# A change to a kernel

A Trainium2 kernel in raw Bass for eight cores. Each change is traced through the code before it is run; then its result is given, and at the end why.

## The inputs

From the reference program:

~~~python
D_MODEL = 1024
BATCH = 16
SEQ = 2048
DEPTH = 1
N_META = 16
POOL_WIDTH = 512
POOL_WINDOWS = (2, 4, 8, 16)
POOL_GROUP = POOL_WIDTH // len(POOL_WINDOWS)
HEAD_DIM = 64
N_HEADS = 8
N_KV_HEADS = 2
Q_PER_KV = N_HEADS // N_KV_HEADS
ATTN_WIDTH = N_HEADS * HEAD_DIM
KV_WIDTH = N_KV_HEADS * HEAD_DIM
WINDOW = 128
BLOCK = 128
ROT_DIM = HEAD_DIM // 4
ROPE_THETA = 500000.0
MIX_WIDTH = POOL_WIDTH + ATTN_WIDTH
IN_WIDTH = POOL_WIDTH + ATTN_WIDTH + 2 * KV_WIDTH
N_GROUPS = 4
EXPERTS_PER_GROUP = 4
N_EXPERTS = N_GROUPS * EXPERTS_PER_GROUP
TOP_K = 2
D_EXPERT = 256
EPS = 1e-6
NEG_INF = -1e30
kernel_name = "hymba_pool_swa_sink_hmoe"
def setup_inputs(seed: int = 0) -> dict:
    key = jax.random.key(seed)
    ks = jax.random.split(key, 20)
    f32 = jnp.float32
    n = lambda k, shape, s: jax.random.normal(k, shape, f32) * s
    return {
        "x": n(ks[0], (BATCH, SEQ, D_MODEL), 1.0),
        "meta_tokens": n(ks[1], (N_META, D_MODEL), 1.0),
        "attn_norm_gain": 1.0 + n(ks[2], (DEPTH, D_MODEL), 0.02),
        "w_in": n(ks[3], (DEPTH, D_MODEL, IN_WIDTH), D_MODEL ** -0.5),
        "w_pool": n(ks[4], (DEPTH, len(POOL_WINDOWS), POOL_GROUP, POOL_GROUP), POOL_GROUP ** -0.5),
        "pool_scale": 1.0 + n(ks[5], (DEPTH, POOL_WIDTH), 0.02),
        "q_norm_gain": 1.0 + n(ks[6], (DEPTH, HEAD_DIM), 0.02),
        "k_norm_gain": 1.0 + n(ks[7], (DEPTH, HEAD_DIM), 0.02),
        "attn_sinks": n(ks[8], (DEPTH, N_HEADS), 0.5),
        "w_out": n(ks[9], (DEPTH, MIX_WIDTH, D_MODEL), MIX_WIDTH ** -0.5),
        "ffn_norm_gain": 1.0 + n(ks[10], (DEPTH, D_MODEL), 0.02),
        "w_group_router": n(ks[11], (DEPTH, D_MODEL, N_GROUPS), D_MODEL ** -0.5),
        "w_expert_router": n(ks[12], (DEPTH, D_MODEL, N_EXPERTS), D_MODEL ** -0.5),
        "w_gate": n(ks[13], (DEPTH, N_EXPERTS, D_MODEL, D_EXPERT), D_MODEL ** -0.5),
        "w_up": n(ks[14], (DEPTH, N_EXPERTS, D_MODEL, D_EXPERT), D_MODEL ** -0.5),
        "w_down": n(ks[15], (DEPTH, N_EXPERTS, D_EXPERT, D_MODEL), D_EXPERT ** -0.5),
    }
~~~

## The kernel

This version passes the check below. Parts that the changes do not touch are left out, as marked.

~~~python
import math
import contextlib
import numpy as np
import concourse.bass as bass
import concourse.mybir as mybir
from concourse.bass_utils import run_bass_kernel_spmd
F32 = mybir.dt.float32
BF16 = mybir.dt.bfloat16
I32 = mybir.dt.int32
ALU = mybir.AluOpType
AF = mybir.ActivationFunctionType
AX = mybir.AxisListType
# ... lines 13 to 16 left out
NTT = NSEQ * SEQ // 128
TPS = SEQ // 128
NJ = 55
NC = 24
HROW = 1028
FAR = 8192.0
# ... lines 23 to 25 left out
THETA = 500000.0
# ... lines 27 to 34 stand in the diff
    nc = bass.Bass("TRN2", target_bir_lowering=False)
# ... lines 36 to 50 left out
    h1s = nc.dram_tensor("h1s", [NSEQ * SEQ, HROW], F32, kind="Internal").ap()
    wscr = nc.dram_tensor("wscr", [NE * 128, WROW], BF16, kind="Internal").ap()
    with contextlib.ExitStack() as st:
        def sb(name, shape, dt=F32):
            return st.enter_context(nc.sbuf_tensor(name, list(shape), dt))
        ident = sb("ident", [128, 128], BF16)
# ... lines 57 to 63 stand in the diff
        iota128 = sb("iota128", [128, 128], BF16)
# ... lines 65 to 70 stand in the diff
                    return s1.enter_context(nc.sbuf_tensor("p1_" + name, list(shape), dt))
                def sem(name):
                    return st.enter_context(nc.semaphore("p1_" + name))
                psum = s1.enter_context(nc.psum_tensor("p1_ps", [128, 4096], F32))
                def fb(b, lo, hi):
                    return psum[:, b * 512 + lo:b * 512 + hi]
# ... lines 77 to 99 left out
                LG = sb1("LG", [128, NTT, 20])
# ... lines 101 to 123 left out
                yt = [sb1("yt%d" % i, [128, 512], BF16) for i in range(2)]
# ... lines 125 to 135 stand in the diff
                l_stg = [sem("l_stg%d" % i) for i in range(4)]
# ... lines 137 to 143 stand in the diff
                    a_sin, a_esb, a_wpf, a_re = [
                        sem("a_" + n) for n in ("cast", "ss", "ln", "rs", "qk", "v", "u", "hl", "hs", "ed", "ep", "em",
                                                "sh", "lh", "rh", "sin", "esb", "wpf", "re")]
                d_id, d_trig, d_tab, d_negC, d_wr, d_wplT, d_wrr, d_wrm, d_mix, d_hr, d_qn, d_qkT, d_yT, d_md, d_mp, d_h1, \
                    d_rd, d_yt, d_lg, d_r, d_pro = [
                        sem("d_" + n) for n in ("id", "trig", "tab", "negC", "wr", "wplT", "wrr", "wrm", "mix", "hr", "qn", "qkT",
                                                "yT", "md", "mp", "h1", "rd", "yt", "lg", "r", "pro")]
                g_x0, g_pro, g_sq, g_rt, g_qfb, g_qfa = [sem("g_" + n) for n in ("x0", "pro", "sq", "rt", "qfb", "qfa")]
# ... lines 152 to 165 left out
                def sp(e):
                    e.dma_start(out=par[:], in_=dr["par"]).then_inc(l_par, 16)
                    for c in range(8):
                        if c >= 4:
                            e.wait_ge(a_cast, c - 3)
                        e.dma_start(out=wstg[:, c % 4, :], in_=dr["w_in"][c * 128:(c + 1) * 128, :]).then_inc(l_stg[c % 4], 16)
                        if c == 1:
                            e.dma_start(out=xt[0][:], in_=dr["xm"]).then_inc(l_xm, 16)
                        if c >= 4:
# ... lines 175 to 181 stand in the diff
                    for s in range(1, LAST + 2):
# ... lines 183 to 193 left out
                            gates(s // 8 - 2)
# ... lines 195 to 203 stand in the diff
                        if s == 2:
# ... lines 205 to 230 left out
                        if 0 <= tb < NTT:
                            first = tb % TPS == 0
# ... lines 233 to 259 left out
                        if a <= NTT:
# ... lines 261 to 264 left out
                                e.wait_ge(a_v, a)
                            e.wait_ge(l_xT[a % NXT], 16 * (a // NXT + 1))
                            if tc >= 1:
                                e.wait_ge(d_lg, tc)
                            for k in range(8):
                                e.matmul(fb(1, 0, 276), lhsT=xT[a % NXT][:, k, :], rhs=win[:, k, 1024:1300], start=(k == 0), stop=(k == 7))
                            for k in range(8):
                                ins = e.matmul(fb(0, 0, 512), lhsT=xT[a % NXT][:, k, :], rhs=win[:, k, 512:1024], start=(k == 0), stop=(k == 7))
# ... lines 273 to 289 left out
                        if 0 <= tb < NTT:
# ... lines 291 to 295 left out
                            for g in range(2):
                                for b in range(4):
                                    o_ = fb(4 + g, b * 65, b * 65 + 65)
# ... lines 299 to 304 left out
                        if 0 <= tc < NTT:
# ... lines 306 to 313 left out
                            if a <= NTT:
                                e.wait_ge(a_v, a + 1)
                            elif tc >= 1:
                                e.wait_ge(d_lg, tc)
                            for j in range(8):
                                src = mixT if j < 4 else yT
                                ins = e.matmul(fb(1, 480, 500), lhsT=src[tc % 2][:, j % 4 * 128:(j % 4 + 1) * 128], rhs=wrm[:, j, :],
                                               start=(j == 0), stop=(j == 7))
# ... lines 322 to 331 left out
                        if a <= NTT:
# ... lines 333 to 335 left out
                                e.wait_ge(a_u, a)
# ... lines 337 to 342 stand in the diff
                            e.wait_ge(l_par, 16)
                        e.wait_ge(l_stg[c % 4], 16 * (c // 4 + 1))
                        e.activation(out=win[:, c, 0:1280], in_=wstg[:, c % 4, :], func=AF.Copy, scale=ag_t[:, c:c + 1]).then_inc(a_cast, 1)
                    def scale_x(n):
# ... lines 347 to 354 left out
                        e.activation(out=rs, in_=ss, func=AF.Ln, scale=1.0 / D, bias=eps_t[:]).then_inc(a_ln, 1)
                        e.wait_ge(a_ln, n + 1)
                        e.activation(out=rs, in_=rs, func=AF.Exp, scale=-0.5).then_inc(a_rs, 1)
# ... lines 358 to 360 left out
                    e.activation(out=sinT, in_=tA, func=AF.Sin, scale=2 * math.pi).then_inc(a_sin, 1)
# ... lines 362 to 368 left out
                    for s in range(0, LAST + 2):
# ... lines 370 to 385 left out
                        if a <= NTT:
# ... lines 387 to 399 left out
                            e.activation(out=vdst, in_=fb(1, 128, 256).rearrange("p (g d) -> p g d", g=2), func=AF.Copy, scale=rs).then_inc(a_v, 1)
                        if a + 1 <= NTT:
                            scale_x(a + 1)
                        if 0 <= th < NTT:
                            ss, rs, rsx = sth[th % 3][:, 0:1], sth[th % 3][:, 1:2], AUX[:, th, 0:1]
# ... lines 405 to 407 left out
                            e.activation(out=rs, in_=ss, func=AF.Ln, scale=1.0 / D, bias=eps_t[:]).then_inc(a_lh, 1)
# ... lines 409 to 411 left out
                            e.activation(out=rsx, in_=rs, func=AF.Exp, scale=-0.5).then_inc(a_rh, 1)
                        if a <= NTT:
                            e.wait_ge(d_hr, a + 1)
# ... lines 415 to 422 stand in the diff
                            else:
                                e.wait_ge(d_r, NROUTE * b + R_D21)
                                e.activation(out=RB[:, :, 55:56], in_=RB[:, :, 54:55], func=AF.Exp).then_inc(a_re, 1)
                        if a <= NTT:
# ... lines 427 to 430 left out
                            e.activation(out=ub[:], in_=fb(2, 0, 512), func=AF.Copy, scale=stx[a % 3][:, 1:2]).then_inc(a_u, 1)
                    e.wait_ge(d_r, NROUTE * 3 + R_GEXP)
                    e.activation(out=RB[:, :, 28:32], in_=RB[:, :, 28:32], func=AF.Exp).then_inc(a_re, 1)
                    e.wait_ge(d_r, NROUTE * 3 + R_D21)
                    e.activation(out=RB[:, :, 55:56], in_=RB[:, :, 54:55], func=AF.Exp).then_inc(a_re, 1)
                def dve(e):
                    npro = [0]
                    def chain(ins):
                        npro[0] += 1
                        ins.then_inc(d_pro, 1)
                        e.wait_ge(d_pro, npro[0])
# ... lines 442 to 488 left out
                    nr = [0]
                    def rop(ins):
                        ins.then_inc(d_r, 1)
                        nr[0] += 1
                    def route(b, part):
                        g0 = 8 * b
                        L = LG[:, g0:g0 + 8, :]
                        gl = L[:, :, 0:4]
                        el = L[:, :, 4:20].rearrange("p t (g e) -> p t g e", g=4)
                        b4, b44 = [128, 8, 4], [128, 8, 4, 4]
                        def c(lo, hi):
                            return RB[:, :, lo:hi]
                        gmax, gwm, gsum, gprob = c(20, 21), c(21, 22), c(22, 23), c(23, 24)
                        goh, gexp, tmp, ig = c(24, 28), c(28, 32), c(32, 48), c(48, 52)
                        m1, m2, d21, aa = c(52, 53), c(53, 54), c(54, 55), c(55, 56)
                        oh1, msk, oh2, den = c(56, 60), c(60, 64), c(64, 68), c(68, 69)
                        om1, om2, lt, ww, tt, uu = c(69, 70), c(70, 71), c(71, 72), c(72, 74), c(74, 76), c(76, 78)
# ... lines 506 to 511 stand in the diff
                            rop(e.tensor_tensor(out=oh, in0=oh, in1=first, op=ALU.mult))
                            e.wait_ge(d_r, nr[0])
                            rop(e.tensor_reduce(out=om, in_=oh, axis=AX.X, op=ALU.max))
                            e.wait_ge(d_r, nr[0])
# ... lines 516 to 537 stand in the diff
                            e.wait_ge(d_r, nr[0])
                            rop(e.tensor_reduce(out=m1, in_=ig, axis=AX.X, op=ALU.max))
                            e.wait_ge(d_r, nr[0])
                            rop(e.tensor_tensor(out=oh1, in0=ig, in1=m1.to_broadcast(b4), op=ALU.is_ge))
                        elif part == 3:
                            only_first(oh1, om1)
                            e.wait_ge(d_r, nr[0])
                            rop(e.scalar_tensor_tensor(out=msk, in0=oh1, scalar=-1e30, in1=ig, op0=ALU.mult, op1=ALU.add))
                        elif part == 4:
                            e.wait_ge(d_r, nr[0])
                            rop(e.tensor_reduce(out=m2, in_=msk, axis=AX.X, op=ALU.max))
# ... lines 549 to 559 stand in the diff
                            e.wait_ge(d_r, nr[0])
                            rop(e.tensor_tensor(out=w1, in0=den, in1=gprob, op=ALU.mult))
                            e.wait_ge(d_r, nr[0])
                            rop(e.tensor_tensor(out=w2, in0=w1, in1=aa, op=ALU.mult))
                            e.wait_ge(d_r, nr[0])
                            rop(e.tensor_tensor(out=tt, in0=ww, in1=lt.to_broadcast([128, 8, 2]), op=ALU.mult))
                            e.wait_ge(d_r, nr[0])
                            rop(e.tensor_tensor(out=uu, in0=ww, in1=tt, op=ALU.subtract))
                            e.wait_ge(d_r, nr[0])
                            rop(e.tensor_tensor(out=AUX[:, g0:g0 + 8, 1:2], in0=c(74, 75), in1=c(77, 78), op=ALU.add))
                            rop(e.tensor_tensor(out=AUX[:, g0:g0 + 8, 2:3], in0=c(75, 76), in1=c(76, 77), op=ALU.add))
                        elif part == 6:
                            rop(e.tensor_tensor(out=mm, in0=oh1, in1=oh2, op=ALU.add))
                            e.wait_ge(d_r, nr[0])
                            for i, (one, two) in enumerate(((c(78, 79), c(79, 81)), (c(79, 80), c(80, 82)), (c(81, 82), RB[:, :, 78:82:2]))):
                                rop(e.tensor_tensor(out=p6[:, :, 2 * i:2 * i + 2], in0=one.to_broadcast([128, 8, 2]), in1=two, op=ALU.mult))
                            e.wait_ge(d_r, nr[0])
                            rop(e.tensor_tensor(out=A24[:, g0:g0 + 8, :].rearrange("p t (g c) -> p t g c", g=4),
                                                in0=goh.unsqueeze(3).to_broadcast([128, 8, 4, 6]),
                                                in1=p6.unsqueeze(2).to_broadcast([128, 8, 4, 6]), op=ALU.mult))
                        elif part == 7:
                            if b == 0:
                                e.wait_ge(g_pro, G_TAB)
# ... lines 583 to 588 stand in the diff
                            e.wait_ge(p_fold, 1)
                            e.tensor_tensor(out=wplT[:].rearrange("p (g c) -> p g c", g=4), in0=hb(4, 0, 512).rearrange("p (g c) -> p g c", g=4),
                                            in1=ps_t.unsqueeze(2).to_broadcast([128, 4, 128]), op=ALU.mult).then_inc(d_wplT, 1)
# ... lines 592 to 595 left out
                        if 0 <= tb < NTT:
# ... lines 597 to 602 left out
                            e.tensor_tensor(out=PT3, in0=PT3, in1=mask_d[:].unsqueeze(1).to_broadcast([128, 8, 128]), op=ALU.mult).then_inc(d_md, 1)
                            if tb % TPS:
                                e.wait_ge(a_ep, nprev(tb))
                                PT3 = PTp[tb % 2].rearrange("p (h t) -> p h t", h=8)
                                e.tensor_tensor(out=PT3, in0=PT3, in1=mask_p[:].unsqueeze(1).to_broadcast([128, 8, 128]), op=ALU.mult).then_inc(d_mp, 1)
# ... lines 608 to 629 left out
                        if 0 <= tc < NTT:
# ... lines 631 to 634 left out
                            e.tensor_tensor(out=h1t[tc % NH][:], in0=psum[:, 3072:4096], in1=xt[(tc + 1) % NX][:], op=ALU.add).then_inc(d_h1, 1)
# ... lines 636 to 648 left out
                        if 0 <= tc < NTT:
                            e.wait_ge(p_rt, tc + 1)
                            e.wait_ge(a_v, tc + 2)
                            e.tensor_tensor(out=LG[:, tc, :], in0=fb(1, 480, 500), in1=LG[:, tc, :], op=ALU.add).then_inc(d_lg, 1)
                        if a <= NTT:
                            e.wait_ge(a_hs, a + 1)
                            if a >= 2:
                                e.wait_ge(g_qfb, a - 1)
                                e.wait_ge(g_rt, 3 * (a - 1))
                            e.tensor_tensor(out=qn[a % 2][:], in0=qk[a % 2][:].rearrange("p (h d) -> p h d", h=10),
                                            in1=hs[a % 2][:].unsqueeze(2).to_broadcast([128, 10, 64]), op=ALU.mult).then_inc(d_qn, 1)
# ... lines 660 to 667 stand in the diff
                    ng = [0]
                    def step(ins):
# ... lines 670 to 765 left out
        def moe():
            with contextlib.ExitStack() as s1:
                def sb1(name, shape, dt=F32):
                    return s1.enter_context(nc.sbuf_tensor("moe_" + name, list(shape), dt))
                def sem(name):
                    return st.enter_context(nc.semaphore("moe_" + name))
                psum = s1.enter_context(nc.psum_tensor("moe_ps", [128, 4096], F32))
                def fb(b, lo, hi):
                    return psum[:, b * 512 + lo:b * 512 + hi]
                def hb(b, lo, hi):
                    return psum[:, b * 512:(b + 1) * 512].bitcast(BF16)[:, lo:hi]
                NROW = 6
                wpl = [[sb1("wpl%d%d" % (r, x), [128, WROW], BF16) for x in range(2)] for r in range(3)]
                hrow = [sb1("hrow%d" % i, [128, HROW]) for i in range(NROW)]
                mb = [sb1("mb%d" % i, [128, 1024], BF16) for i in range(2)]
                mT = [sb1("mT%d" % i, [128, 8, 128], BF16) for i in range(3)]
                sg = [sb1("sg%d" % i, [128, 256]) for i in range(2)]
# ... lines 783 to 832 stand in the diff
                        e.indirect_dma_start(out=hrow[j % NROW][:, :], out_offset=None, in_=h1s,
                                             in_offset=bass.IndirectOffsetOnAxis(ap=tok[:, turn_of[j]:turn_of[j] + 1], axis=0),
                                             bounds_check=last_row, oob_is_err=False).then_inc(l_row[j % NROW], 16)
# ... lines 836 to 840 left out
                    def weights(j):
                        if j >= 3:
                            e.wait_ge(p_dn, 2 * (j - 2))
                        t = turn_of[j]
                        for x in range(2):
# ... lines 846 to 856 stand in the diff
                        if j >= 1:
# ... lines 858 to 860 left out
                        if j + NROW - 1 < NJ:
                            gather(j + NROW - 1)
                    scatter(NJ - 1)
# ... lines 864 to 889 stand in the diff
                            e.wait_ge(d_mb, j + 1)
# ... lines 891 to 947 left out
                def act(e):
# ... lines 949 to 953 left out
                    def turned(j, x):
                        e.wait_ge(p_th, 2 * j + x + 1)
# ... lines 956 to 961 stand in the diff
                        if j < NJ:
                            silu(j, 0)
# ... lines 964 to 1022 stand in the diff
                    e.tensor_copy(out=tok[:], in_=tokf[:]).then_inc(d_tok, 1)
                    def norm(j):
                        e.wait_ge(l_row[j % NROW], 16 * (j // NROW + 1))
# ... lines 1026 to 1028 left out
                        e.scalar_tensor_tensor(out=mb[j % 2][:], in0=h[:, 0:1024], scalar=h[:, 1024:1025], in1=fgb[:],
                                               op0=ALU.mult, op1=ALU.mult).then_inc(d_mb, 1)
# ... lines 1031 to 1035 left out
                    def hidden(j, x):
# ... lines 1037 to 1039 left out
                        e.scalar_tensor_tensor(out=hid[x][:], in0=sg[x][:], scalar=hrow[j % NROW][:, 1025 + x:1026 + x], in1=fb(2 + x, 256, 512),
                                               op0=ALU.mult, op1=ALU.mult).then_inc(d_hid, 1)
                    def add(j):
# ... lines 1043 to 1132 left out
    return np.concatenate(outs, axis=0)
~~~

## The check

Each version is built for the chip and then run in the instruction-level simulator with its race detector on. The run must end, and the outputs must be finite and agree with the reference within bounds. A version can fail by a data race, a semaphore race, a deadlock, NaN or inf, wrong values, a read of memory that it has not written, or a refusal by the build. The simulator fills memory that was never written with NaN and refuses most reads of bytes that still belong to an earlier tile.

## Change 1, to the kernel above

~~~diff
--- before.py
+++ after.py
@@ -27,8 +27,9 @@
 INV_FREQ = [1.0 / (THETA ** (i / 8.0)) for i in range(8)]
 LAST = NTT + 3
 NX, NXT, NH = 7, 4, 3
-NROUTE = 45
-R_GEXP, R_D21, R_GATES = 4, 20, 32
+NROUTE = 46
+R_GEXP, R_D21, R_GATES = 8, 19, 33
+R_LAST_A24, R_LAST_GATES = 3 * 46 + 27, 3 * 46 + 38
 def nprev(t):
     return t - t // TPS
 def build_nc():
@@ -57,7 +58,7 @@
         tri = sb("tri", [128, 128], BF16)
         ones128 = sb("ones128", [128, 128], BF16)
         A24 = sb("A24", [128, NTT, NC], BF16)
-        Acum = sb("Acum", [128, NTT + 1, NC], BF16)
+        Acum = sb("Acum", [128, NTT - 7, NC], BF16)
         AUX = sb("AUX", [128, NTT, 4])
         fgb = sb("fgb", [128, 1024])
         iota55 = sb("iota55", [128, NJ])
@@ -65,6 +66,13 @@
         i128 = sb("i128", [128, NTT])
         pcol = sb("pcol", [128, 1])
         steps = sb("steps", [128, 2, NC], BF16)
+        spare = sb("spare", [128, 5120])
+        lo1 = spare[:].bitcast(BF16)[:, 0:4096].rearrange("p (i q) -> p i q", i=NTT)
+        hi0 = sb("hi0", [128, NTT])
+        baseb = sb("baseb", [128, NC], BF16)
+        widx = sb("widx", [128, 2, NJ], I32)
+        run_first = (0, 19, 37)
+        o_aux = st.enter_context(nc.semaphore("o_aux"))
         def phase1():
             with contextlib.ExitStack() as s1:
                 def sb1(name, shape, dt=F32):
@@ -125,11 +133,25 @@
                 yT = [sb1("yT%d" % i, [128, 512], BF16) for i in range(2)]
                 mixT = [sb1("mixT%d" % i, [128, 512], BF16) for i in range(2)]
                 h1t = [sb1("h1t%d" % i, [128, 1024]) for i in range(NH)]
-                wstg = sb1("wstg", [128, 4, 1280])
+                wstg = spare[:].rearrange("p (a b) -> p a b", a=4)
+                small = sb1("small", [128, 8])
+                smalli = sb1("smalli", [128, 1], I32)
+                dcol = sb1("dcol", [128, 2])
+                ntb = sb1("ntb", [128, 1], BF16)
+                ntri = sb1("ntri", [128, NC], BF16)
+                cls = sb1("cls", [128, 2 * NJ], BF16)
+                exf = sb1("exf", [128, 2, NJ])
+                same = sb1("same", [128, 2, NJ])
+                wif = sb1("wif", [128, 2, NJ])
+                rk = sb1("rk", [128, 8, NC])
+                rank8 = sb1("rank8", [128, 8])
+                hif8 = sb1("hif8", [128, 8])
+                hii8 = sb1("hii8", [128, 8], I32)
+                lo8 = sb1("lo8", [128, 8])
                 posi = sb1("posi", [128, 17], I32)
                 posf = sb1("posf", [128, 17])
                 wo1 = PT
-                woT = wstg[:].rearrange("p a b -> p (a b)").bitcast(BF16)[:, 0:8192].rearrange("p (k c) -> p k c", k=8)
+                woT = spare[:].bitcast(BF16)[:, 0:8192].rearrange("p (k c) -> p k c", k=8)
                 ag_t, fgc, ps_t = par[:, 0:8], par[:, 8:16], par[:, 16:20]
                 wrs = par[:, 20:180].rearrange("p (k n) -> p k n", k=8)
                 l_xm, l_par, l_fg, l_wp, l_wo1, l_wo2, l_woT = [sem("l_" + n) for n in ("xm", "par", "fg", "wp", "wo1", "wo2", "woT")]
@@ -137,7 +159,10 @@
                 l_x = [sem("l_x%d" % i) for i in range(NX)]
                 l_xT = [sem("l_xT%d" % i) for i in range(NXT)]
                 o_h = [sem("o_h%d" % i) for i in range(NH)]
-                o_w, o_aux = sem("o_w"), sem("o_aux")
+                o_w = sem("o_w")
+                p_step, p_cnt, p_rank, p_base, p_cls = [sem("p_" + n) for n in ("step", "cnt", "rank", "base", "cls")]
+                d_c, d_cls, d_rk, d_lo = [sem("d_" + n) for n in ("c", "cls", "rk", "lo")]
+                (C_DCOL, C_CNT, C_INT, C_FLT, C_NTB, C_NTRI, C_START) = range(1, 8)
                 p_q, p_u, p_tqk, p_sd, p_sp, p_sm, p_pl, p_pv, p_ty, p_wo, p_rt, p_fold = [
                     sem("p_" + n) for n in ("q", "u", "tqk", "sd", "sp", "sm", "pl", "pv", "ty", "wo", "rt", "fold")]
                 a_cast, a_ss, a_ln, a_rs, a_qk, a_v, a_u, a_hl, a_hs, a_ed, a_ep, a_em, a_sh, a_lh, a_rh, \
@@ -175,7 +200,7 @@
                             e.dma_start(out=xt[c - 3][:], in_=dr["x"][(c - 4) * 128:(c - 3) * 128, :]).then_inc(l_x[c - 3], 16)
                     e.dma_start(out=fgb[:], in_=dr["fg"].partition_broadcast(128)).then_inc(l_fg, 16)
                     def gates(b):
-                        e.wait_ge(d_r, NROUTE * b + R_GATES)
+                        e.wait_ge(d_r, NROUTE * b + R_GATES if b < 3 else R_LAST_GATES)
                         with nc.allow_non_contiguous_dma(reason="four numbers of a row"):
                             e.dma_start(out=h1s[b * 1024:(b + 1) * 1024, 1024:1028].rearrange("(t p) c -> p t c", p=128),
                                         in_=AUX[:, 8 * b:8 * b + 8, :]).then_inc(o_aux, 16)
@@ -195,9 +220,17 @@
                     gates(3)
                     for i in range(NH):
                         e.wait_ge(o_h[i], 16 * ((NTT - i + NH - 1) // NH))
-                    e.wait_ge(o_aux, 16 * 4)
                     e.wait_ge(l_fg, 16)
                 def pe(e):
+                    def rank(b):
+                        for i in range(8 * b, 8 * b + 8):
+                            o_ = fb(0 if b == 3 else 1, 280 + i % 8 * NC, 280 + (i % 8 + 1) * NC)
+                            e.matmul(o_, lhsT=tri[:], rhs=A24[:, i, :], start=True, stop=False)
+                            if b == 3:
+                                for n in range(24, i):
+                                    e.matmul(o_, lhsT=ones128[:], rhs=A24[:, n, :], start=False, stop=False)
+                            ins = e.matmul(o_, lhsT=ones128[:], rhs=Acum[:, min(i, 24), :], start=False, stop=True)
+                        ins.then_inc(p_rank, 1)
                     e.wait_ge(d_id, 1)
                     for s in range(0, LAST + 1):
                         a, tb, tc = s, s - 3, s - 4
@@ -337,6 +370,29 @@
                             for k in range(8):
                                 ins = e.matmul(fb(2, 0, 512), lhsT=xT[a % NXT][:, k, :], rhs=win[:, k, 0:512], start=(k == 0), stop=(k == 7))
                             ins.then_inc(p_u, 1)
+                        if s in (20, 28):
+                            b = s // 8 - 2
+                            e.wait_ge(d_r, NROUTE * (b + 1))
+                            if b:
+                                e.wait_ge(d_lo, b)
+                            rank(b)
+                    for t in range(2):
+                        ins = e.matmul(fb(0, t, t + 1)[0:NC, :], lhsT=steps[:, t, :], rhs=ones128[:, 0:1], start=True, stop=True)
+                    ins.then_inc(p_step, 1)
+                    e.wait_ge(d_r, NROUTE * 3)
+                    e.wait_ge(d_lo, 2)
+                    rank(2)
+                    e.wait_ge(d_r, R_LAST_A24)
+                    e.matmul(fb(0, 8, 9)[0:NC, :], lhsT=Acum[:, 24, :], rhs=ones128[:, 0:1], start=True, stop=False)
+                    for i in range(24, NTT):
+                        ins = e.matmul(fb(0, 8, 9)[0:NC, :], lhsT=A24[:, i, :], rhs=ones128[:, 0:1], start=False, stop=(i == NTT - 1))
+                    ins.then_inc(p_cnt, 1)
+                    rank(3)
+                    e.wait_ge(d_c, C_NTRI)
+                    e.matmul(fb(2, 0, NC), lhsT=ones128[0:NC, :], rhs=ntri[0:NC, :], start=True, stop=True).then_inc(p_base, 1)
+                    e.matmul(fb(2, 32, 33)[0:NC, :], lhsT=tri[0:NC, 0:NC], rhs=ntb[0:NC, :], start=True, stop=True).then_inc(p_base, 1)
+                    e.wait_ge(d_cls, 1)
+                    e.matmul(fb(2, 64, 64 + 2 * NJ), lhsT=ones128[0:NC, :], rhs=cls[0:NC, :], start=True, stop=True).then_inc(p_cls, 1)
                 def act(e):
                     def wcast(c):
                         if c == 0:
@@ -415,8 +471,8 @@
                             e.activation(out=hs[a % 2][:], in_=hs[a % 2][:], func=AF.Ln, scale=1.0 / 64, bias=eps_t[:]).then_inc(a_hl, 1)
                             e.wait_ge(a_hl, a + 1)
                             e.activation(out=hs[a % 2][:], in_=hs[a % 2][:], func=AF.Exp, scale=-0.5).then_inc(a_hs, 1)
-                        if s >= 13 and s % 8 in (5, 1):
-                            b, second = divmod(s - 13, 8)
+                        if s >= 14 and s % 8 in (6, 1):
+                            b, second = divmod(s - 14, 8)
                             if not second:
                                 e.wait_ge(d_r, NROUTE * b + R_GEXP)
                                 e.activation(out=RB[:, :, 28:32], in_=RB[:, :, 28:32], func=AF.Exp).then_inc(a_re, 1)
@@ -506,6 +562,7 @@
                         mm, p6 = c(78, 82), c(82, 88)
                         w1, w2 = c(72, 73), c(73, 74)
                         tmp4 = tmp.rearrange("p t (g e) -> p t g e", g=4)
+                        rsx = AUX[:, g0:g0 + 8, 0:1]
                         first = wt4[:].unsqueeze(1).to_broadcast(b4)
                         def only_first(oh, om):
                             e.wait_ge(d_r, nr[0])
@@ -516,22 +573,18 @@
                             rop(e.tensor_tensor(out=oh, in0=oh, in1=om.to_broadcast(b4), op=ALU.is_equal))
                         if part == 0:
                             e.wait_ge(d_lg, g0 + 8)
-                            e.wait_ge(a_rh, g0 + 8)
                             if b:
                                 e.wait_ge(d_r, nr[0])
-                            rop(e.tensor_tensor(out=L, in0=L, in1=AUX[:, g0:g0 + 8, 0:1].to_broadcast([128, 8, 20]), op=ALU.mult))
-                            e.wait_ge(d_r, nr[0])
                             rop(e.tensor_reduce(out=gmax, in_=gl, axis=AX.X, op=ALU.max))
                             e.wait_ge(d_r, nr[0])
                             rop(e.tensor_tensor(out=goh, in0=gl, in1=gmax.to_broadcast(b4), op=ALU.is_ge))
                             rop(e.tensor_tensor(out=gexp, in0=gl, in1=gmax.to_broadcast(b4), op=ALU.subtract))
                         elif part == 1:
                             only_first(goh, gwm)
-                            e.wait_ge(a_re, 2 * b + 1)
-                            rop(e.tensor_reduce(out=gsum, in_=gexp, axis=AX.X, op=ALU.add))
-                            e.wait_ge(d_r, nr[0])
-                            rop(e.reciprocal(out=gprob, in_=gsum))
+                            e.wait_ge(d_r, nr[0])
                             rop(e.tensor_tensor(out=tmp4, in0=el, in1=goh.unsqueeze(3).to_broadcast(b44), op=ALU.mult))
+                            e.wait_ge(a_rh, g0 + 8)
+                            rop(e.tensor_tensor(out=gexp, in0=gexp, in1=rsx.to_broadcast(b4), op=ALU.mult))
                         elif part == 2:
                             e.wait_ge(d_r, nr[0])
                             rop(e.tensor_reduce(out=ig, in_=tmp.rearrange("p t (g e) -> p t e g", g=4), axis=AX.X, op=ALU.add))
@@ -549,11 +602,16 @@
                             e.wait_ge(d_r, nr[0])
                             rop(e.tensor_tensor(out=oh2, in0=msk, in1=m2.to_broadcast(b4), op=ALU.is_ge))
                             rop(e.tensor_tensor(out=d21, in0=m2, in1=m1, op=ALU.subtract))
+                            e.wait_ge(d_r, nr[0])
+                            rop(e.tensor_tensor(out=d21, in0=d21, in1=rsx, op=ALU.mult))
                             only_first(oh2, om2)
                         elif part == 5:
+                            e.wait_ge(a_re, 2 * b + 2)
                             e.wait_ge(d_r, nr[0])
                             rop(e.tensor_tensor(out=lt, in0=om1, in1=om2, op=ALU.is_gt))
-                            e.wait_ge(a_re, 2 * b + 2)
+                            rop(e.tensor_reduce(out=gsum, in_=gexp, axis=AX.X, op=ALU.add))
+                            e.wait_ge(d_r, nr[0])
+                            rop(e.reciprocal(out=gprob, in_=gsum))
                             rop(e.tensor_scalar(out=den, in0=aa, scalar1=1.0, scalar2=None, op0=ALU.add))
                             e.wait_ge(d_r, nr[0])
                             rop(e.reciprocal(out=den, in_=den))
@@ -583,6 +641,23 @@
                             for i in range(g0, g0 + 8):
                                 e.wait_ge(d_r, nr[0])
                                 rop(e.tensor_tensor(out=Acum[:, i + 1, :], in0=Acum[:, i, :], in1=A24[:, i, :], op=ALU.add))
+                    nk = [0]
+                    def kop(ins):
+                        nk[0] += 1
+                        ins.then_inc(d_rk, 1)
+                        e.wait_ge(d_rk, nk[0])
+                    def places(b):
+                        g0 = 8 * b
+                        e.wait_ge(p_rank, b + 1)
+                        kop(e.tensor_tensor(out=rk[:], in0=fb(0 if b == 3 else 1, 280, 472).rearrange("p (i c) -> p i c", c=NC),
+                                            in1=A24[:, g0:g0 + 8, :], op=ALU.mult))
+                        kop(e.tensor_reduce(out=rank8[:], in_=rk[:], axis=AX.X, op=ALU.add))
+                        kop(e.tensor_scalar(out=hif8[:], in0=rank8[:], scalar1=1.0 / 128, scalar2=-0.498, op0=ALU.mult, op1=ALU.add))
+                        kop(e.tensor_copy(out=hii8[:], in_=hif8[:]))
+                        kop(e.tensor_copy(out=hi0[:, g0:g0 + 8], in_=hii8[:]))
+                        kop(e.scalar_tensor_tensor(out=lo8[:], in0=hi0[:, g0:g0 + 8], scalar=-128.0, in1=rank8[:], op0=ALU.mult, op1=ALU.add))
+                        e.tensor_tensor(out=lo1[:, g0:g0 + 8, :], in0=iota128[:].unsqueeze(1).to_broadcast([128, 8, 128]),
+                                        in1=lo8[:].unsqueeze(2).to_broadcast([128, 8, 128]), op=ALU.is_equal).then_inc(d_lo, 1)
                     for s in range(0, LAST + 1):
                         a, tb, tc = s, s - 3, s - 4
                         if s == 2:
@@ -660,8 +735,48 @@
                         if s >= 12:
                             b, part = divmod(s - 12, 8)
                             route(b, part)
-                    for part in range(8):
+                        if s in (21, 29):
+                            places(s // 8 - 2)
+                    for part in (0, 1, 2, 3, 4, 6):
                         route(3, part)
+                    def chain2(ins, val):
+                        ins.then_inc(d_c, 1)
+                        e.wait_ge(d_c, val)
+                    e.wait_ge(p_step, 1)
+                    chain2(e.tensor_copy(out=dcol[0:NC, :], in_=fb(0, 0, 2)[0:NC, :]), C_DCOL)
+                    sm = [small[0:NC, i:i + 1] for i in range(4)]
+                    e.wait_ge(p_cnt, 1)
+                    chain2(e.tensor_scalar(out=sm[0], in0=fb(0, 8, 9)[0:NC, :], scalar1=1.0 / 128, scalar2=127.0 / 128 - 0.499,
+                                           op0=ALU.mult, op1=ALU.add), C_CNT)
+                    chain2(e.tensor_copy(out=smalli[0:NC, :], in_=sm[0]), C_INT)
+                    chain2(e.tensor_copy(out=sm[2], in_=smalli[0:NC, :]), C_FLT)
+                    chain2(e.tensor_copy(out=ntb[0:NC, :], in_=sm[2]), C_NTB)
+                    chain2(e.tensor_scalar(out=ntri[0:NC, :], in0=tri[0:NC, 0:NC], scalar1=sm[2], scalar2=None, op0=ALU.mult), C_NTRI)
+                    places(2)
+                    e.wait_ge(p_base, 2)
+                    chain2(e.tensor_copy(out=sm[3], in_=fb(2, 32, 33)[0:NC, :]), C_START)
+                    for t in range(2):
+                        ins = e.tensor_scalar(out=cls[0:NC, t * NJ:(t + 1) * NJ], in0=iota55[0:NC, :], scalar1=sm[3],
+                                              scalar2=dcol[0:NC, t:t + 1], op0=ALU.is_ge, op1=ALU.mult)
+                    ins.then_inc(d_cls, 1)
+                    e.tensor_copy(out=baseb[:], in_=fb(2, 0, NC))
+                    route(3, 5)
+                    n = [C_START]
+                    def then(ins):
+                        n[0] += 1
+                        ins.then_inc(d_c, 1)
+                        e.wait_ge(d_c, n[0])
+                    e.wait_ge(p_cls, 1)
+                    then(e.tensor_copy(out=exf[:].rearrange("p x t -> p (x t)"), in_=fb(2, 64, 64 + 2 * NJ)))
+                    then(e.tensor_tensor(out=same[:, :, 1:NJ], in0=exf[:, :, 1:NJ], in1=exf[:, :, 0:NJ - 1], op=ALU.is_equal))
+                    for t in run_first:
+                        ins = e.memset(same[:, :, t:t + 1], 0.0)
+                    then(ins)
+                    then(e.tensor_scalar(out=wif[:], in0=exf[:], scalar1=128.0, scalar2=pcol[:], op0=ALU.mult, op1=ALU.add))
+                    then(e.tensor_scalar(out=same[:], in0=same[:], scalar1=FAR, scalar2=-1.0, op0=ALU.mult, op1=ALU.add))
+                    then(e.tensor_tensor(out=wif[:], in0=wif[:], in1=same[:], op=ALU.add))
+                    e.tensor_copy(out=widx[:], in_=wif[:])
+                    places(3)
                 def pool(e):
                     def made(ins):
                         ins.then_inc(g_pro, 1)
@@ -783,50 +898,27 @@
                 hid = [sb1("hid%d" % i, [128, 256], BF16) for i in range(2)]
                 hidT = [sb1("hidT%d" % i, [128, 256], BF16) for i in range(2)]
                 ybuf = [sb1("ybuf%d" % i, [128, 1024]) for i in range(3)]
-                small = sb1("small", [128, 8])
-                smalli = sb1("smalli", [128, 1], I32)
-                dcol = sb1("dcol", [128, 2])
-                ntb = sb1("ntb", [128, 1], BF16)
-                ntri = sb1("ntri", [128, NC], BF16)
-                base = sb1("base", [128, NC])
-                cls = sb1("cls", [128, 2 * NJ], BF16)
-                slotm = sb1("slotm", [128, NTT, NC])
-                slot = sb1("slot", [128, NTT])
+                slotm = sb1("slotm", [128, NTT, NC], BF16)
                 hif = sb1("hif", [128, NTT])
-                hii = sb1("hii", [128, NTT], I32)
-                lo = sb1("lo", [128, NTT])
                 hi1 = sb1("hi1", [128, NTT, NJ], BF16)
                 hiA = sb1("hiA", [128, NTT, NJ], BF16)
                 hiB = sb1("hiB", [128, NTT, NJ], BF16)
-                lo1 = sb1("lo1", [128, NTT, 128], BF16)
-                exf = sb1("exf", [128, 2, NJ])
-                same = sb1("same", [128, 2, NJ])
-                wif = sb1("wif", [128, 2, NJ])
-                widx = sb1("widx", [128, 2, NJ], I32)
                 tokf = sb1("tokf", [128, NJ])
                 tokp = sb1("tokp", [128, NJ])
                 tok = sb1("tok", [128, NJ], I32)
                 l_w = [[sem("l_w%d%d" % (r, x)) for x in range(2)] for r in range(3)]
                 l_row = [sem("l_row%d" % i) for i in range(NROW)]
                 o_y = [sem("o_y%d" % i) for i in range(3)]
-                g_zero, d_c, d_cls, d_widx, d_lo, d_hi, d_tok = [
-                    sem(n) for n in ("g_zero", "d_c", "d_cls", "d_widx", "d_lo", "d_hi", "d_tok")]
-                p_step, p_cnt, p_rank, p_base, p_cls, p_tok = [sem("p_" + n) for n in ("step", "cnt", "rank", "base", "cls", "tok")]
+                a_zero, d_hi1, d_hi, a_hi, d_c, d_tok, p_tok = [sem(n) for n in ("a_zero", "d_hi1", "d_hi", "a_hi", "d_c", "d_tok", "p_tok")]
                 p_t, p_gu, p_th, p_dn = [sem("p_" + n) for n in ("t", "gu", "th", "dn")]
                 a_sg, a_hT = sem("a_sg"), sem("a_hT")
                 d_mb, d_mT, d_hid, d_add = sem("d_mb"), sem("d_mT"), sem("d_hid"), sem("d_add")
-                (C_DCOL, C_CNT, C_INT, C_FLT, C_NTB, C_NTRI, C_START) = range(1, 8)
-                first = (0, 19, 37, NJ)
-                turn_of = [first[i % 3] + i // 3 for i in range(NJ)]
+                turn_of = [run_first[i % 3] + i // 3 for i in range(NJ)]
                 def pool(e):
                     bounds = [e.alloc_register("last%d" % i) for i in range(2)]
                     e.reg_mov(bounds[0], NSEQ * SEQ - 1)
                     e.reg_mov(bounds[1], NE * 128 - 1)
                     last_row, last_weight = [e.snap(r, donate=True) for r in bounds]
-                    for i in range(NROW):
-                        ins = e.memset(hrow[i][:], 0.0)
-                    ins.then_inc(g_zero, 1)
-                    e.wait_ge(g_zero, 1)
                     def gather(j):
                         if j >= NROW:
                             e.wait_ge(d_add, j - NROW + 1)
@@ -846,11 +938,14 @@
                             e.indirect_dma_start(out=wpl[j % 3][x][:, :], out_offset=None, in_=wscr,
                                                  in_offset=bass.IndirectOffsetOnAxis(ap=widx[:, x, t:t + 1], axis=0),
                                                  bounds_check=last_weight, oob_is_err=False).then_inc(l_w[j % 3][x], 16)
-                    e.wait_ge(d_widx, 1)
                     weights(0)
+                    e.wait_ge(o_aux, 16 * 4)
+                    e.wait_ge(a_zero, 1)
+                    e.wait_ge(d_tok, 1)
+                    for j in range(3):
+                        gather(j)
                     weights(1)
-                    e.wait_ge(d_tok, 1)
-                    for j in range(NROW - 1):
+                    for j in range(3, NROW - 1):
                         gather(j)
                     weights(2)
                     for j in range(NJ):
@@ -864,26 +959,13 @@
                     for i in range(3):
                         e.wait_ge(o_y[i], 16 * ((NJ - i + 2) // 3))
                 def pe(e):
-                    for t in range(2):
-                        ins = e.matmul(fb(7, t, t + 1)[0:NC, :], lhsT=steps[:, t, :], rhs=ones128[:, 0:1], start=True, stop=True)
-                    ins.then_inc(p_step, 1)
-                    e.matmul(fb(2, 0, 1)[0:NC, :], lhsT=Acum[:, NTT, :], rhs=ones128[:, 0:1], start=True, stop=True).then_inc(p_cnt, 1)
-                    for i in range(NTT):
-                        o_ = fb(i // 16, i % 16 * NC, (i % 16 + 1) * NC)
-                        e.matmul(o_, lhsT=tri[:], rhs=A24[:, i, :], start=True, stop=False)
-                        ins = e.matmul(o_, lhsT=ones128[:], rhs=Acum[:, i, :], start=False, stop=True)
-                    ins.then_inc(p_rank, 1)
-                    e.wait_ge(d_c, C_NTRI)
-                    e.matmul(fb(3, 0, NC), lhsT=ones128[0:NC, :], rhs=ntri[0:NC, :], start=True, stop=True).then_inc(p_base, 1)
-                    e.matmul(fb(4, 0, 1)[0:NC, :], lhsT=tri[0:NC, 0:NC], rhs=ntb[0:NC, :], start=True, stop=True).then_inc(p_base, 1)
-                    e.wait_ge(d_cls, 1)
-                    e.matmul(fb(6, 0, 2 * NJ), lhsT=ones128[0:NC, :], rhs=cls[0:NC, :], start=True, stop=True).then_inc(p_cls, 1)
-                    e.wait_ge(d_hi, 2)
-                    for i in range(NTT):
-                        if i % 8 == 0:
-                            e.wait_ge(d_lo, i // 8 + 1)
-                        e.matmul(fb(5, 0, NJ), lhsT=lo1[:, i, :], rhs=hiA[:, i, :], start=(i == 0), stop=False)
-                        ins = e.matmul(fb(5, 0, NJ), lhsT=lo1[:, i, :], rhs=hiB[:, i, :], start=False, stop=(i == NTT - 1))
+                    for n in range(2):
+                        if n == 0:
+                            e.wait_ge(d_hi, 1)
+                        else:
+                            e.wait_ge(a_hi, 1)
+                        for i in range(NTT):
+                            ins = e.matmul(fb(5, 0, NJ), lhsT=lo1[:, i, :], rhs=(hiA, hiB)[n][:, i, :], start=(n == 0 and i == 0), stop=(n == 1 and i == NTT - 1))
                     ins.then_inc(p_tok, 1)
                     def flip(j, k):
                         if k == 0:
@@ -956,6 +1038,11 @@
                         if j >= 1:
                             e.wait_ge(p_dn, 2 * j)
                         e.activation(out=hidT[x][:], in_=hb(4 + x, 0, 256), func=AF.Copy).then_inc(a_hT, 1)
+                    for i in range(NROW):
+                        ins = e.activation(out=hrow[i][:], in_=pcol[:].to_broadcast([128, HROW]), func=AF.Copy, scale=0.0)
+                    ins.then_inc(a_zero, 1)
+                    e.wait_ge(d_hi1, 1)
+                    e.activation(out=hiB[:], in_=hi1[:], func=AF.Copy, scale=pcol[:]).then_inc(a_hi, 1)
                     for j in range(NJ + 1):
                         if j >= 1:
                             turned(j - 1, 1)
@@ -964,59 +1051,18 @@
                             turned(j, 0)
                             silu(j, 1)
                 def dve(e):
-                    def chain(ins, val):
-                        ins.then_inc(d_c, 1)
-                        e.wait_ge(d_c, val)
-                    e.wait_ge(p_step, 1)
-                    chain(e.tensor_copy(out=dcol[0:NC, :], in_=fb(7, 0, 2)[0:NC, :]), C_DCOL)
-                    sm = [small[0:NC, i:i + 1] for i in range(4)]
-                    e.wait_ge(p_cnt, 1)
-                    chain(e.tensor_scalar(out=sm[0], in0=fb(2, 0, 1)[0:NC, :], scalar1=1.0 / 128, scalar2=127.0 / 128 - 0.499,
-                                          op0=ALU.mult, op1=ALU.add), C_CNT)
-                    chain(e.tensor_copy(out=smalli[0:NC, :], in_=sm[0]), C_INT)
-                    chain(e.tensor_copy(out=sm[2], in_=smalli[0:NC, :]), C_FLT)
-                    chain(e.tensor_copy(out=ntb[0:NC, :], in_=sm[2]), C_NTB)
-                    chain(e.tensor_scalar(out=ntri[0:NC, :], in0=tri[0:NC, 0:NC], scalar1=sm[2], scalar2=None, op0=ALU.mult), C_NTRI)
-                    e.wait_ge(p_base, 2)
-                    n = [C_START]
+                    n = [0]
                     def then(ins):
                         n[0] += 1
                         ins.then_inc(d_c, 1)
                         e.wait_ge(d_c, n[0])
-                    e.tensor_copy(out=sm[3], in_=fb(4, 0, 1)[0:NC, :]).then_inc(d_c, 1)
-                    e.wait_ge(d_c, C_START)
-                    for t in range(2):
-                        ins = e.tensor_scalar(out=cls[0:NC, t * NJ:(t + 1) * NJ], in0=iota55[0:NC, :], scalar1=sm[3],
-                                              scalar2=dcol[0:NC, t:t + 1], op0=ALU.is_ge, op1=ALU.mult)
-                    ins.then_inc(d_cls, 1)
-                    then(e.tensor_scalar(out=base[:], in0=fb(3, 0, NC), scalar1=128.0, scalar2=None, op0=ALU.mult))
-                    e.wait_ge(p_cls, 1)
-                    then(e.tensor_copy(out=exf[:].rearrange("p x t -> p (x t)"), in_=fb(6, 0, 2 * NJ)))
-                    then(e.tensor_tensor(out=same[:, :, 1:NJ], in0=exf[:, :, 1:NJ], in1=exf[:, :, 0:NJ - 1], op=ALU.is_equal))
-                    for r in range(3):
-                        ins = e.memset(same[:, :, first[r]:first[r] + 1], 0.0)
-                    then(ins)
-                    then(e.tensor_scalar(out=wif[:], in0=exf[:], scalar1=128.0, scalar2=pcol[:], op0=ALU.mult, op1=ALU.add))
-                    then(e.tensor_scalar(out=same[:], in0=same[:], scalar1=FAR, scalar2=-1.0, op0=ALU.mult, op1=ALU.add))
-                    then(e.tensor_tensor(out=wif[:], in0=wif[:], in1=same[:], op=ALU.add))
-                    e.tensor_copy(out=widx[:], in_=wif[:]).then_inc(d_widx, 1)
-                    e.wait_ge(p_rank, 1)
-                    then(e.tensor_tensor(out=slotm[:].rearrange("p (h i) c -> p h i c", h=2),
-                                         in0=psum[:, 0:1024].rearrange("p (h x) -> p h x", h=2)[:, :, 0:16 * NC].rearrange("p h (i c) -> p h i c", c=NC),
-                                         in1=base[:].unsqueeze(1).unsqueeze(1).to_broadcast([128, 2, 16, NC]), op=ALU.add))
-                    then(e.tensor_tensor(out=slotm[:], in0=slotm[:], in1=A24[:], op=ALU.mult))
-                    then(e.tensor_reduce(out=slot[:], in_=slotm[:], axis=AX.X, op=ALU.add))
-                    then(e.tensor_scalar(out=hif[:], in0=slot[:], scalar1=1.0 / 128, scalar2=-0.498, op0=ALU.mult, op1=ALU.add))
-                    then(e.tensor_copy(out=hii[:], in_=hif[:]))
-                    then(e.tensor_copy(out=hif[:], in_=hii[:]))
-                    then(e.scalar_tensor_tensor(out=lo[:], in0=hif[:], scalar=-128.0, in1=slot[:], op0=ALU.mult, op1=ALU.add))
-                    then(e.tensor_tensor(out=hi1[:], in0=iota55[:].unsqueeze(1).to_broadcast([128, NTT, NJ]),
-                                         in1=hif[:].unsqueeze(2).to_broadcast([128, NTT, NJ]), op=ALU.is_equal))
+                    then(e.tensor_tensor(out=slotm[:], in0=A24[:], in1=baseb[:].unsqueeze(1).to_broadcast([128, NTT, NC]), op=ALU.mult))
+                    then(e.tensor_reduce(out=hif[:], in_=slotm[:], axis=AX.X, op=ALU.add))
+                    then(e.tensor_tensor(out=hif[:], in0=hif[:], in1=hi0[:], op=ALU.add))
+                    e.tensor_tensor(out=hi1[:], in0=iota55[:].unsqueeze(1).to_broadcast([128, NTT, NJ]),
+                                    in1=hif[:].unsqueeze(2).to_broadcast([128, NTT, NJ]), op=ALU.is_equal).then_inc(d_hi1, 1)
+                    e.wait_ge(d_hi1, 1)
                     e.tensor_tensor(out=hiA[:], in0=hi1[:], in1=i128[:].unsqueeze(2).to_broadcast([128, NTT, NJ]), op=ALU.mult).then_inc(d_hi, 1)
-                    e.tensor_scalar(out=hiB[:], in0=hi1[:], scalar1=pcol[:], scalar2=None, op0=ALU.mult).then_inc(d_hi, 1)
-                    for q in range(4):
-                        e.tensor_tensor(out=lo1[:, 8 * q:8 * q + 8, :], in0=iota128[:].unsqueeze(1).to_broadcast([128, 8, 128]),
-                                        in1=lo[:, 8 * q:8 * q + 8].unsqueeze(2).to_broadcast([128, 8, 128]), op=ALU.is_equal).then_inc(d_lo, 1)
                     e.wait_ge(p_tok, 1)
                     then(e.tensor_scalar(out=tokp[:], in0=fb(5, 0, NJ), scalar1=0.0, scalar2=FAR, op0=ALU.is_equal, op1=ALU.mult))
                     then(e.scalar_tensor_tensor(out=tokf[:], in0=fb(5, 0, NJ), scalar=-1.0, in1=tokp[:], op0=ALU.add, op1=ALU.add))
~~~

### Trace

1. Hunks in order.
 - Constants: `NROUTE` 46, `R_GEXP` 8, `R_D21` 19, `R_GATES` 33, plus `R_LAST_A24` and `R_LAST_GATES`.
 - `Acum` shrinks to 25 columns.
 - `spare`, `lo1`, `hi0`, `baseb`, `widx` and `o_aux` become shared. `wstg` and `woT` are views of `spare`, and small tiles move into phase 1.
 - SP: `gates` gets a special last value, and the `o_aux` wait leaves.
 - PE: `rank` writes bank 1 (b<3) or bank 0 (b=3), columns 280..472. The tail uses banks 0 and 2.
 - ACT: the route exponentials move to s%8 in (6,1).
 - DVE: `route` is reordered, `places` is added, and the tail runs parts (0,1,2,3,4,6), then 5.
 - MoE: placement work leaves, ACT zeroes `hrow` and makes `hiB`, and the token sum is reordered.

2. Route counts. Part 0 has 3 ops. Part 1 has `only_first` (3), `tmp4` (7) and scaled `gexp` (8), which meets `R_GEXP`. Part 2 reaches 11 and part 3 reaches 15. Part 4 has m2 16, oh2 17, d21 18 and scaled d21 19, which meets `R_D21`; `only_first` ends at 22. Part 5 runs lt 23, gsum 24, gprob 25, den 26 and 27, w1 28, w2 29, tt 30, uu 31, AUX 32 and 33, which meets `R_GATES`. Part 6 ends at 38 and part 7 at 46. In batch 3, part 6 comes before part 5: 22+5=27 is `R_LAST_A24`, and 27+11=38 is `R_LAST_GATES`. All constants agree.

3. ACT timing. `divmod(s - 14, 8)` gives s=14 (0,0), s=17 (0,3), s=22 (1,0), and lastly s=30 and s=33 for b=2. Op 8 is issued at DVE s=13 and op 19 at s=16. Part 5 at s=17 waits `a_re` 2b+2, which ACT's s=17 supplies after DVE's s=16. Batch 3 is served after ACT's loop. No cycle shows here. Dropping the in-place scaling of `L` keeps the ordering if rsx, an exponential, is positive, and both exponent arguments get rsx, so the values hold.

4. `Acum` bounds. Part 7 of b=2 writes `Acum[:, 24, :]`, the last of 25. `rank(3)` uses `min(i, 24)` and adds `A24` tiles 24..i-1 with `ones128`. The count likewise adds `A24` tiles 24..31 to `Acum[24]`. The sums are right and in bounds.

5. The shortened tail: does each part still have its waits? `for part in (0, 1, 2, 3, 4, 6)` puts part 6 directly after part 4. Part 4 ends in `only_first(oh2, om2)`, whose last instruction is `rop(e.tensor_tensor(out=oh, in0=oh, in1=om.to_broadcast(b4), op=ALU.is_equal))`, op 22 of the batch, writing `oh2` in `RB` columns 64..68. Nothing waits after it; `rop` only increments `d_r` and `nr`. Part 6 opens with `rop(e.tensor_tensor(out=mm, in0=oh1, in1=oh2, op=ALU.add))`, and neither it nor the head of `route` has a wait.

6. Was this covered before? In parts order 4, 5, 6, part 5 begins with `e.wait_ge(d_r, nr[0])`, counting op 22, so part 6 read a settled `oh2`. For batches 0 to 2 this still holds. In batch 3 the last wait before `mm` is inside `only_first`, before op 22, and covers op 21. So op 23 reads all of op 22's output with no semaphore between them. The Trainium skill's Vector engine page says that the pipeline drain does not make a same-engine read-after-write safe, with stale reads measured. The other adjacent producer and consumer pairs in `route` have a `d_r` wait. This is an unordered write and read on every run.

7. PSUM bank 1 with `rank(0)`. At PE s=20, tc=16, the router matmuls write `fb(1, 480, 500)`, and `rank(0)` ends the iteration. Its printed wait is `d_r >= 46`, met at the end of DVE s=19. DVE s=20 then reads `fb(1, 480, 500)` into `LG[:, 16, :]`, signalling `d_lg` 17. The next printed PE wait for `d_lg` 17 is in s=21. Does anything printed keep `rank(0)` off bank 1 during that read? `a_u` at a=20 only concerns the previous tile's ACT copy. Lines 333 to 335 are left out, so this rests on the printed waits. The columns are disjoint, but the Trainium skill's PSUM page counts a collision by bank and quadrant, not by address.

8. The same question for `places(0)` at DVE s=21: it reads `fb(1, 280, 472)` after that step's `d_lg` 18. PE s=22 waits `d_lg` 18 before `fb(1, 0, 276)`, and that count is already reached before `places` runs. The only `d_lo` wait is at s=28. Some left-out wait might separate them, but no printed line does.

9. Bank 0 in the tail. `p_cnt` releases DVE's read of `fb(0, 8, 9)`, while PE goes straight on to `rank(3)`, which writes `fb(0, 280, 472)`. No wait stands between `ins.then_inc(p_cnt, 1)` and `rank(3)`. Earlier, DVE copies `fb(0, 0, 2)` right after part 6, whose op 27 also releases PE's count matmuls into bank 0. These are two more bank overlaps between engines.

10. Accumulation bits: each `rank` group finishes before the next `start=True`, and a cleared bit leaves finished data in place. The values survive.

11. Aliasing: `lo1` occupies 8192 B of `spare`'s 20480 B, first written at s=21, long after the staging of the prologue; `woT`'s readers are in left-out lines. `hi0`, `baseb` and `widx` are each written in phase 1 under the same names before MoE reads them. The code between the two phases is left out.

12. MoE: `gather` follows waits on `o_aux` 64, `a_zero` and `d_tok`. `hiB` is written by ACT after `d_hi1` and read after `a_hi`. The matmul group starts at n=0, i=0 and stops at n=1, i=31. These edges are complete.

13. Weighing. Step 5 is certain on every schedule and depends on printed lines only: `mm` reads `oh2` with no wait after its writer. Steps 7 to 9 are unordered accesses to one PSUM bank, steps 7 and 8 met earlier in time (s=20 onward) but partly beside unseen lines. Both belong to the same class. Counts, values and termination look right, so the forecast is that the race detector stops this version with a data race.

Verdict before the run: it fails with a data race (chance of passing: 6 in 100).

### Result

The version failed with a data race.

~~~text
PsumBankConflict: PSUM bank conflict (core 0): DVE READ(p1_ps) and the earlier PE WRITE(p1_ps) both use PSUM bank 1, partitions 0-31, and nothing orders them: the earlier instruction is PE instruction #1819 and engine DVE is only synchronized with PE instructions through #1798.
Prior Instruction I-2442 :  PE Matmult out=[dt.float32@p1_ps_set+936:[[4096, 128], [1, 24]]] in=[dt.bfloat16@A24_set+144:[[768, 128], [1, 24]], dt.bfloat16@tri_set:[[128, 128], [1, 128]]] start_tensor_calc=True stop_tensor_calc=False tile_size=(128, 128) tile_position=(0, 0) 
Current Instruction I-6039 : DVE TensorTensor out=[dt.float32@p1_LG_set+320:[[640, 128], [1, 20]]] in=[dt.float32@p1_ps_set+992:[[4096, 128], [1, 20]], dt.float32@p1_LG_set+320:[[640, 128], [1, 20]]] op=AluOpType.add  update:S[p1_d_lg]++1
~~~

## Trying a fix

Step 7: PE #1819 is `rank(0)` at p1_ps+936, the DVE read at +992 is LG tile 16 (+320), and #1798 precedes `rank(0)`. Mended too: steps 5, 8 and 9, and the `baseb` copy, which reads bank 2 after `d_cls` releases the PE write there.

~~~diff
--- before.py
+++ after.py
@@ -300,4 +300,6 @@
                             if tc >= 1:
                                 e.wait_ge(d_lg, tc)
+                            if s in (22, 30):
+                                e.wait_ge(d_rk, 6 * (s // 8 - 2) + 1)
                             for k in range(8):
                                 e.matmul(fb(1, 0, 276), lhsT=xT[a % NXT][:, k, :], rhs=win[:, k, 1024:1300], start=(k == 0), stop=(k == 7))
@@ -374,4 +376,5 @@
                             b = s // 8 - 2
                             e.wait_ge(d_r, NROUTE * (b + 1))
+                            e.wait_ge(d_lg, tc + 1)
                             if b:
                                 e.wait_ge(d_lo, b)
@@ -384,8 +387,10 @@
                     rank(2)
                     e.wait_ge(d_r, R_LAST_A24)
+                    e.wait_ge(d_c, C_DCOL)
                     e.matmul(fb(0, 8, 9)[0:NC, :], lhsT=Acum[:, 24, :], rhs=ones128[:, 0:1], start=True, stop=False)
                     for i in range(24, NTT):
                         ins = e.matmul(fb(0, 8, 9)[0:NC, :], lhsT=A24[:, i, :], rhs=ones128[:, 0:1], start=False, stop=(i == NTT - 1))
                     ins.then_inc(p_cnt, 1)
+                    e.wait_ge(d_c, C_CNT)
                     rank(3)
                     e.wait_ge(d_c, C_NTRI)
@@ -628,4 +633,5 @@
                             rop(e.tensor_tensor(out=AUX[:, g0:g0 + 8, 2:3], in0=c(75, 76), in1=c(76, 77), op=ALU.add))
                         elif part == 6:
+                            e.wait_ge(d_r, nr[0])
                             rop(e.tensor_tensor(out=mm, in0=oh1, in1=oh2, op=ALU.add))
                             e.wait_ge(d_r, nr[0])
@@ -755,4 +761,5 @@
                     places(2)
                     e.wait_ge(p_base, 2)
+                    e.tensor_copy(out=baseb[:], in_=fb(2, 0, NC))
                     chain2(e.tensor_copy(out=sm[3], in_=fb(2, 32, 33)[0:NC, :]), C_START)
                     for t in range(2):
@@ -760,5 +767,4 @@
                                               scalar2=dcol[0:NC, t:t + 1], op0=ALU.is_ge, op1=ALU.mult)
                     ins.then_inc(d_cls, 1)
-                    e.tensor_copy(out=baseb[:], in_=fb(2, 0, NC))
                     route(3, 5)
                     n = [C_START]
~~~

PE now writes bank 1 only after `d_lg` 17 or 25, and again at s=22 and s=30 only after the first op of `places`, counts 1 and 7 of `d_rk`. Banks 0 and 2 get the same order in the tail. No count changes, and each new PE wait is met by DVE work that needs only earlier PE work, as far as printed. The risk lies in left-out lines: other users of these banks, the readers of `spare`, and the phase boundary. Chance of passing: 77 in 100.

The patched version passed the check.

The run confirms that the patched program passes the check; it was not run on a chip. The patch cures the bank 1 fault by making PE wait for the DVE reads of that bank. It gives up some overlap: `rank` at s=20 and 28 waits for the logits add, the bank 1 matmuls at s=22 and 30 for the first op of `places`, and the tail's count matmuls and `rank(3)` for two DVE reads. No run tested the other hunks alone.

## Why change 1 failed

The rule is in the message and in the Trainium skill's PSUM page: accesses of two engines must be ordered by bank and quadrant, so disjoint columns do not help. A semaphore covers only the matmuls issued up to its increment, and `p_rt` is raised before `rank(0)`. Before the change these lines were safe because phase 1 had no `rank`: the `d_lg` wait of the next step came before PE wrote bank 1 again.

That page measured collisions on trn2 with error 1004 and wrong reads, so an overlap in time would raise that error on a chip too, and the read could return wrong values.

The trace in hindsight. The outcome was forecast rightly, but with the wrong fault ranked first: step 13 rests on step 5, in batch 3. Step 7 derived the reported pair correctly, and the result settles its doubt about left-out lines.

False: step 8, "The only `d_lo` wait is at s=28". The tail also has `e.wait_ge(d_lo, 2)` before `rank(2)`. Step 1's "The tail uses banks 0 and 2" leaves out that `rank(2)` writes bank 1. Step 9 looked at bank 0 and missed the bank 2 overlap between the `baseb` copy and the matmul that `d_cls` releases.

No run showed steps 5, 8 and 9 as faults of their own. Each stands in the printed lines of the failing version, step 8 with lines left out. The patched version has a wait for each: part 6 opens with `e.wait_ge(d_r, nr[0])`, a `d_rk` wait covers step 8, and `C_DCOL` and `C_CNT` cover step 9. The `baseb` copy now comes before the `d_cls` increment.

To carry over. When matmuls are added to a PSUM bank that another engine also uses, check that waits, direct or through a chain, order them against every read and write by another engine in the same bank and the same 32-partition quadrants, even at disjoint columns; a semaphore raised before the new matmuls does not cover them.
